# A change to a kernel

A Trainium2 kernel in raw Bass. Each change is traced through the code before it is run; then its result is given, and at the end why.

## The inputs

From the reference program:

~~~python
D_MODEL = 1024
BATCH = 1
SEQ = 1024
DEPTH = 1
CHUNK = 64
HEAD_DIM = 64
PLE_DIM = 256
EPS = 1e-6
A_HEADS = 8
A_KV_HEADS = 2
A_GROUP = A_HEADS // A_KV_HEADS
A_WINDOW = 128
A_BAND_CHUNKS = A_WINDOW // CHUNK
A_WIDTH = A_HEADS * HEAD_DIM
A_QKV = (A_HEADS + 2 * A_KV_HEADS) * HEAD_DIM
B_HEADS = 16
B_HEAD_DIM = 64
B_WIDTH = B_HEADS * B_HEAD_DIM
B_GROUPS = 2
B_STATE = 128
B_CONV = 4
B_XBC = B_WIDTH + 2 * B_GROUPS * B_STATE
B_IN = B_WIDTH + B_XBC + B_HEADS
C_HEADS = 8
C_WIDTH = C_HEADS * HEAD_DIM
C_LEFT_CHUNKS = 8
C_BAND_CHUNKS = C_LEFT_CHUNKS + 1
C_REL_FUTURE = CHUNK - 1
C_REL_PAST = 256
C_REL_SIZE = C_REL_FUTURE + C_REL_PAST + 1
C_QKV = 3 * C_WIDTH
MIX_WIDTH = A_WIDTH + B_WIDTH + C_WIDTH
IN_WIDTH = A_QKV + B_IN + C_QKV
PEER_HEADS = 8
PEER_KEYS = 128
PEER_EXPERTS = PEER_KEYS * PEER_KEYS
PEER_KEY_DIM = 256
PEER_TOPK = 16
PEER_TOKEN_BLOCK = 128
kernel_name = "hybrid_stream_swa_ssd_chunkrel_peer"
~~~

The reference program's inputs, by name, type and shape:

~~~text
x: float32 [1, 1024, 1024]
p: float32 [1, 1, 1024, 256]
mix_norm: float32 [1, 1024]
w_in: float32 [1, 1024, 4880]
a_q_norm: float32 [1, 64]
a_k_norm: float32 [1, 64]
a_sinks: float32 [1, 8]
a_out_norm: float32 [1, 512]
b_conv_w: float32 [1, 4, 1536]
b_conv_b: float32 [1, 1536]
b_dt_bias: float32 [1, 16]
b_a_log: float32 [1, 16]
b_d: float32 [1, 16]
b_out_norm: float32 [1, 1024]
c_q_norm: float32 [1, 64]
c_k_norm: float32 [1, 64]
c_rel_bias: float32 [1, 8, 320]
c_out_norm: float32 [1, 512]
w_out: float32 [1, 2048, 1024]
ffn_norm: float32 [1, 1024]
peer_w_query: float32 [1, 1024, 2048]
peer_sub_keys: float32 [1, 8, 2, 128, 128]
peer_u: float32 [1, 16384, 1024]
peer_v: float32 [1, 16384, 1024]
ple_norm: float32 [1, 1024]
ple_w_gate: float32 [1, 1024, 1024]
ple_w_proj: float32 [1, 256, 1024]
~~~

## The kernel

This version passes the check below. Parts that the changes do not touch are left out, as marked.

~~~python
from contextlib import ExitStack
import numpy as np
import concourse.bass as bass
from concourse import mybir
F32 = mybir.dt.float32
U32 = mybir.dt.uint32
ALU = mybir.AluOpType
ACT = mybir.ActivationFunctionType
AX = mybir.AxisListType
P = 128
SEQ, D = 1024, 1024
TILES = SEQ // P
DCH = D // P
CHUNK, HD = 64, 64
# ... lines 15 to 35 left out
RW, UNIT, WCH = 3, 512, 4
RU, RV, Q = 7, 9, 4
STEPS = P // Q
MORE_U, MORE_V = 4, 4
KEPT = 2
GROW_U, GROW_V = 742, 702
# ... lines 42 to 46 left out
PART = 2 * TOPK
SEG_PARTS = 4
PARTS = KK // PART
BEHIND = PART + LAG
SLOTS = SEQ + BEHIND
LAST = TILES - 1
CLASSES = 4
CLASS = P // CLASSES
CLASS_ROWS = PART // CLASSES
QUARTER = D // Q
# ... lines 57 to 72 left out
    at = [((i + 0.5) / len(steps), n, i) for n, steps in enumerate(lists) for i in range(len(steps))]
# ... lines 74 to 84 left out
    for n, (_, t) in enumerate(c_items(g, half)):
# ... lines 86 to 118 left out
def c_steps(g):
    out = []
    for half in range(2):
        items, units = c_items(g, half), c_units(g, half)
        ahead = 3
# ... lines 124 to 175 left out
def front_steps(g):
# ... lines 177 to 188 left out
    mixed = [("y_t", which, t, 0) for which in "ac" for t in tiles_of(g)]
# ... lines 190 to 217 left out
    last = own_o(1, (1, 3))
# ... lines 219 to 227 left out
def slot_steps(n):
    t, h, s = n // KK, n // TOPK % PH, n % TOPK
    out = [("slot", n)]
    k, at = divmod(n - TOP_AT, TOPK)
    k += 2
    if 2 <= k < TILES * PH and 0 <= at <= 10 and at % 2 == 0:
        out.append(("top", k, at // 2))
    if 2 <= k < TILES * PH and at == 15:
        out.append(("g_exp", k))
    if 2 <= k - 1 < TILES * PH and at == 4:
        out.append(("g_norm", k - 1))
    if n == 1:
        out.append(("g_norm", 1))
    if t < LAST and h == 6 and s == 8 and through_hbm(t + 1):
        out.append(("un_in", t + 1))
    if n < SEQ and n % PART == PART - 1:
        out.append(("gelu", n // PART))
    if t < LAST and h == PH - 1 and s == TOPK - 1:
        out.append(("un", t + 1))
    if PART < n <= SEQ + 3 and n % PART == 3:
        out.append(("weigh", n // PART - 1))
    done = n - P - BEHIND
    if done % P == 0 and done >= 0:
        out.append(("add", done // P))
    out += class_steps(n)
    row = n + 3 - BEHIND
    if 0 <= row < SEQ and row % (EDGE * Q) == 0:
        out.append(("spread", row // (EDGE * Q)))
    return out
def gate_steps(t):
    return [("g_in", t), ("g_root", t), ("g_p", t), ("g_t", t, 0), ("g_t", t, 1), ("g_mm", t, 0), ("g_mm", t, 1), ("g_sig", t),
# ... lines 259 to 271 stand in the diff
    return divmod(begun, CLASS_ROWS) if t == LAST and begun >= 0 else (None, 0)
FRONT_SPANS = [(26, 229), (229, 481), (481, 733)]
GATE_AT = [740 + 38 * t for t in range(LAST)]
def slot_time(n):
    full = BEHIND
# ... lines 277 to 279 left out
def beside_slots():
    todo = {}
    def put(n, step):
        todo.setdefault(n, []).append(step)
    late = query_steps(0, [2, 3])
    for n, steps in zip(SECOND_AT, second_tile()):
        for step in steps:
            put(n, step)
    for i, step in enumerate(late):
        put(18 + 8 * i // len(late), step)
# ... lines 290 to 292 left out
        n, first, last = begin, slot_time(begin), slot_time(end)
        for step, c in zip(steps, cost):
# ... lines 295 to 298 left out
    put(1, ("rows", 0))
    for m in range(1, TILES * PARTS):
        put(m * PART + 25, ("rows", m))
    for m in range(TILES * PARTS):
        put(m * PART + PART + 6, ("w_turn", m))
    for t, n in enumerate(GATE_AT):
        for i, step in enumerate(gate_steps(t)):
            put(n + (4 if n < SEQ else 6) * i, step)
    put(SLOTS - 56, ("g_in", LAST))
    put(SLOTS - 52, ("g_p", LAST))
    put(SLOTS - 32, ("l_ple",))
# ... lines 310 to 315 left out
def by_scalar(kind, t):
    return t < LAST if kind == "g_t" else t >= (1 if kind == "n2_t" else GT)
# ... lines 318 to 321 left out
class Bank:
    def __init__(self, place, before, waits, begin, done):
        self.place, self.n, self.waits, self.begin, self.done = place, before, waits, begin, done
class BankPlan:
    def __init__(self):
        self.filled, self.copied, self.banks, self.used = {}, {}, {}, {}
        self.last, self.held, self.turn = {}, {}, 0
    def take(self, key, pool, width, copies, counted=True, hold=False):
        free = [b for b in pool if b not in self.held.values()]
        places = [(b,) for b in free] if width == 1 else [(b, b + 1) for b in free if b % 2 == 0 and b + 1 in free]
        place = min(places, key=lambda banks: (max(self.used.get(b, -1) for b in banks), banks))
        name = "b" + "".join(str(b) for b in place)
        waits = sorted({self.last[b] for b in place if b in self.last})
# ... lines 335 to 348 left out
def plan_banks():
# ... lines 350 to 358 left out
    for n, step in order:
# ... lines 360 to 398 left out
        elif kind in ("a_s", "c_s"):
# ... lines 400 to 407 left out
            plan.release(("a_out", at[0]))
        elif kind == "c_v" and at[2] == 0:
            plan.take(("c_out", at[0], at[1]), pool, 1, GT, counted=False, hold=True)
        elif kind == "c_o":
# ... lines 412 to 418 stand in the diff
            plan.take(step, pool, 1, 4 if kind in ("n1_t", "y_t", "n2_t", "g_t") and by_scalar(kind, t) else singles[kind] + (step == ("g_p", LAST)))
        if n < BEHIND:
            at_acc = sorted({plan.last[b] for b in (4, 5) if b in plan.last})
        if n < 0:
# ... lines 423 to 430 left out
class Trunk:
    def __init__(self, nc, ctx, io):
# ... lines 433 to 436 left out
        self.bank = plan.banks
# ... lines 438 to 442 left out
        self.ps = ctx.enter_context(nc.psum_tensor("ps", [P, 8, 512], F32))
        two = lambda b: self.ps[:, b:b + 2, :].rearrange("p k n -> p (k n)")
        self.place = {f"b{b}": self.ps[:, b, :] for b in range(8)}
        self.place.update({f"b{b}{b + 1}": two(b) for b in range(0, 8, 2)})
# ... lines 447 to 453 left out
        self.mix_gain, self.ffn_gain, self.out_gain, self.ple_gain, self.qk_gain, self.sink, rows, taps, self.conv_bias, wdt = self.const_parts()
        self.rows = rows.rearrange("p (j h) -> p j h", h=B_HEADS)
# ... lines 456 to 460 left out
        self.u_ring = sb("u_ring", [P, RU, D])
# ... lines 462 to 528 left out
        self.fT = cut(14336, 1024).rearrange("p (c n) -> p c n", n=P)
        self.gate = cut(15360, 1024)
        self.g_square = cut(16384, 1024)
        self.hg = cut(17408, 2048).rearrange("p (b n) -> p b n", n=D)
        self.p_tok = cut(19456, PLE)
        self.p_T = cut(19712, PLE).rearrange("p (c n) -> p c n", n=P)
# ... lines 535 to 548 stand in the diff
        self.z_late = cut(18432, 2048).rearrange("p (t n) -> p t n", n=B_WIDTH)
        self.seg_early = [self.v_ring[:, 2 * t:2 * t + 2, :] for t in range(GT)]
        self.rs = sb("rs", [P, TILES])
        self.spread = sb("spread", [P, 32 + 2 * EDGE * Q * 32])
        self.wT = sb("wT", [P, PART])
# ... lines 554 to 575 left out
        self.stream = dram("stream", (SEQ, D))
        self.after = dram("after", (SEQ, D))
# ... lines 578 to 590 left out
        for g in range(GROUPS):
# ... lines 592 to 596 left out
            for i, step in enumerate(ends):
                if g * UNITS + i in self.turn_of:
                    self.block_end.setdefault(step, []).append(self.turn_of[g * UNITS + i])
        sem = lambda name: ctx.enter_context(nc.semaphore(name))
        used = sorted({b.place for b in self.bank.values()})
# ... lines 602 to 609 left out
        self.hg_in = [sem(f"hg{b}_in") for b in range(2)]
        self.h_in = [sem(f"h{b}_in") for b in range(2)]
        (self.consts_in, self.row_in, self.tile_here, self.tile_held, self.h_out, self.scores_taken, self.consts_made, self.a_dist, self.ext_made,
# ... lines 613 to 619 left out
         self.idx_full, self.best_full, self.gexp_full, self.gates_full, self.u_free, self.v_free, self.gelu_full, self.weights_full,
         self.spread_full, self.sum_full, self.after_out, self.wg_in, self.p_in, self.g_root, self.g_rs, self.g_done,
         self.late_made, self.late_sum, self.late_here, self.late_own, self.late_T_full, self.late_square, self.late_folded, self.late_root,
         self.late_rs_full, self.late_ple, self.late_mm, self.late_sig, self.late_done, self.stored) = (sem(name) for name in (
# ... lines 624 to 631 left out
            "idx_full best_full gexp_full gates_full u_free v_free gelu_full weights_full "
            "spread_full sum_full after_out wg_in p_in g_root g_rs g_done "
            "late_made late_sum late_here late_own late_T_full late_square late_folded late_root "
            "late_rs_full late_ple late_mm late_sig late_done stored").split())
    def const_parts(self):
        at, parts = 0, []
        for n in CONSTS.values():
            parts.append(self.consts[:, at:at + n])
            at += n
        return parts
    def u_slot(self, n):
        if n < GROW_U:
            return self.u_ring[:, n % RU, :], self.u_in[n % RU], n // RU * 16 + 16
        turn, slot = divmod(n - GROW_U, RU + MORE_U)
# ... lines 646 to 651 stand in the diff
        return self.kept[t - LAST + KEPT] if LAST - KEPT <= t < LAST else self.hg[:, t % 2, :]
    def c_logits_of(self, no):
        return self.third_logits if no % 3 == 2 else self.c_logits[:, no % 3, :]
    def z_of(self, g):
        return self.z_late if g else self.z_early
# ... lines 657 to 663 left out
    def block_src(self, u):
        g, i = divmod(u, UNITS)
# ... lines 666 to 669 left out
    def v_slot(self, n):
        if n < GROW_V:
            return self.v_ring[:, n % RV, :], self.v_in[n % RV], n // RV * 16 + 16
        turn, slot = divmod(n - GROW_V, RV + MORE_V)
        if slot < MORE_V:
            return self.v_more[:, slot, :], self.v_in[RV + slot], turn * 16 + 16
        return self.v_ring[:, slot - MORE_V, :], self.v_in[slot - MORE_V], (GROW_V // RV + turn) * 16 + 16
def sync_program(nc, sp, k, io):
    x = io["x"][0]
    rows = lambda ap, t: ap[t * P:(t + 1) * P, :]
    pitch = C_NEAR + P
    every = k.c_bias_all.rearrange("q (h m) -> q h m", h=C_HEADS)
    def filled(key):
        b = k.bank[key]
        sp.wait_ge(k.filled[b.place], b.n + 1)
    def copied(key):
        b = k.bank[key]
        sp.wait_ge(k.copied[b.place], b.done)
# ... lines 688 to 706 left out
    def load_x(t):
        sp.dma_start(k.x_in[:, t % 2, :], rows(x, t)).then_inc(k.x_here[t % 2], 16)
# ... lines 709 to 732 left out
    def before_out(g):
# ... lines 734 to 737 left out
        for lt in range(GT):
            sp.dma_start(k.h_of(g * GT + lt), rows(x, g * GT + lt)).then_inc(k.h_in[lt], 16)
# ... lines 740 to 742 left out
    def keep_tiles(g):
        for t in filter(through_hbm, tiles_of(g)):
            for c in range(2):
                copied(("o", g, c, t % GT))
            sp.dma_start(rows(k.stream, t), k.h_of(t)).then_inc(k.h_out, 16)
# ... lines 748 to 756 left out
    def stream_in(t):
        sp.wait_ge(k.h_out, 16 * (t // GT))
        if t < LAST:
# ... lines 760 to 762 left out
        sp.dma_start(k.tile_io[:, t % 2, :], rows(k.stream, t)).then_inc(k.tile_here, 16)
    def gate_weights():
        for lt in range(GT):
            filled(("q_s", LAST - GT + 1 + lt, QUERY_UNITS - 1))
        sp.dma_start(k.wg, io["ple_w_gate"][0].rearrange("(c p) n -> p c n", p=P)).then_inc(k.wg_in, 16)
        sp.dma_start(k.wp, io["ple_w_proj"][0].rearrange("(c p) n -> p c n", p=P)).then_inc(k.wg_in, 16)
    def gate_tile(t):
        if t:
            filled(("g_p", t - 1))
        sp.dma_start(k.p_tok, rows(io["p"][0, 0], t)).then_inc(k.p_in, 16)
        if t < LAST - KEPT:
            sp.wait_ge(k.after_out, 16 * (t + 1))
            if t >= 2:
                sp.wait_ge(k.stored, 16 * (t - 1))
            sp.dma_start(k.hg[:, t % 2, :], rows(k.after, t)).then_inc(k.hg_in[t % 2], 16)
    def store(t):
        sp.wait_ge(k.g_done, t + 1)
# ... lines 780 to 788 stand in the diff
        if step == ("p", 0, "aq", 1):
            keep_bias_rows()
        elif step == ("p", 0, "ck", 1):
            repeat_bias_rows()
        elif step == ("x", 0, 5):
# ... lines 794 to 830 left out
        elif kind == "add" and at[0] < LAST - KEPT:
            sp.wait_ge(k.sum_full, at[0] + 1)
            sp.dma_start(rows(k.after, at[0]), k.tile_io[:, at[0] % 2, :]).then_inc(k.after_out, 16)
# ... lines 834 to 844 left out
    sp.wait_ge(k.stored, 16 * (LAST + CLASSES * Q))
def gpsimd_program(nc, pool, k, io):
# ... lines 847 to 863 left out
    def front_gone():
        pool.wait_ge(k.tile_held, GROUPS - 1)
        pool.wait_ge(k.h_out, 16 * (GROUPS - 1))
        for lt in range(GT):
            b = k.bank["q_s", LAST - GT + 1 + lt, QUERY_UNITS - 1]
            pool.wait_ge(k.copied[b.place], b.done)
    def gather_u(n):
# ... lines 871 to 875 left out
        if n >= GROW_U + MORE_U:
            pool.wait_ge(k.u_free, n - RU - MORE_U + 1)
        elif RU <= n < GROW_U:
            pool.wait_ge(k.u_free, n - RU + 1)
        row, here, _ = k.u_slot(n)
        nc.gpsimd.indirect_dma_start(row, None, io["peer_u"][0],
                                     bass.IndirectOffsetOnAxis(ap=k.idx_u[:, t % 2, j:j + 1], axis=0)).then_inc(here, 16)
    def gather_v(n):
        m, r = divmod(n, PART)
        column = r % Q * (PART // Q) + r // Q
        if r == 0:
            b = k.bank["rows", m]
            pool.wait_ge(k.copied[b.place], b.done)
        if n == KEPT_QUERY:
            b = k.bank["p", 0, "q0", GT - 1]
            pool.wait_ge(k.filled[b.place], b.n + 1)
        if n >= GROW_V + MORE_V:
            pool.wait_ge(k.v_free, (n - RV - MORE_V) // Q + 1)
        elif RV <= n < GROW_V:
            pool.wait_ge(k.v_free, (n - RV) // Q + 1)
        row, here, _ = k.v_slot(n)
# ... lines 897 to 904 left out
def scalar_program(nc, act, k):
    chain = Chain(act, k.act_link)
    act_fn = nc.scalar.activation
    def filled(key):
        b = k.bank[key]
        act.wait_ge(k.filled[b.place], b.n + 1)
        return b, k.place[b.place], k.copied[b.place]
    def copied(key):
        b = k.bank[key]
        act.wait_ge(k.copied[b.place], b.done)
# ... lines 915 to 971 left out
        last = k.sq_no[g, "aq" if kind == "a" else kind, GT - 1]
        act.wait_ge(k.sq_sum, last + 1)
        at, n = dict(a=(0, 20), ck=(20, 16), cq=(36, 16))[kind]
# ... lines 975 to 980 left out
        _, ps, copied_ = filled(("a_k", g))
# ... lines 982 to 984 left out
        _, ps, copied_ = filled(("a_turn", t))
# ... lines 986 to 988 left out
        _, ps, copied_ = filled(("c_turn", t, kind))
# ... lines 990 to 1002 left out
        _, ps, copied_ = filled(key)
# ... lines 1004 to 1006 left out
        part = k.a_sink[:, t % GT, :]
        act_fn(part, part, ACT.Exp, scale=-1.0).then_inc(k.se_exp, 1)
# ... lines 1009 to 1012 left out
        part = k.c_logits_of(o)[:, 0:len(c_keys(t)) * P]
        act_fn(part, part, ACT.Exp, bias=k.c_neg[:, lt, i:i + 1], scale=-1.0, accum_out=k.c_sum[:, lt, i:i + 1]).then_inc(k.c_p_full, 1)
    def x_copy(g, c):
        _, ps, copied_ = filled(("x", g, c))
# ... lines 1017 to 1032 left out
    def dt_soft(g):
        if g == 0:
            act.wait_ge(k.consts_in, 16)
            act_fn(k.rows[:, 1, :], k.rows[:, 1, :], ACT.Exp).then_inc(k.rows_ready, 1)
# ... lines 1037 to 1039 left out
    def cs(g):
        b, ps, copied_ = filled(("cs", g))
# ... lines 1042 to 1047 left out
        act.wait_ge(copied_, b.done)
        act_fn(k.to_end[:], k.to_end[:], ACT.Exp).then_inc(k.tables_full, 1)
    def z(t, u):
        _, ps, copied_ = filled(("z", t, u))
# ... lines 1052 to 1058 left out
        for i, part in enumerate(parts):
# ... lines 1060 to 1062 left out
        for i, part in enumerate(parts):
            act_fn(part, part, ACT.Copy, scale=k.ms[:, 2 + i:3 + i]).then_inc(k.yn_full, 1)
    def b_seg_part(t, i):
        g, lt = divmod(t, GT)
        b, ps, copied_ = filled(("b_seg", t, i))
# ... lines 1068 to 1077 left out
        if i == SEG_PARTS - 1:
            act.wait_ge(copied_, b.done)
# ... lines 1080 to 1094 left out
    def b_turn(t, c):
        b, ps, copied_ = filled(("b_turn", t, c))
        copied(("y_t", "b", t - GT, 1))
        act.wait_ge(copied_, b.begin + 1)
        scale_heads(k.y_b[:, t % GT, c * B_HALF:(c + 1) * B_HALF], ps, k.rows[:, 2, :], c * 8).then_inc(copied_, 1)
    def b_off(t, c):
        _, ps, copied_ = filled(("b_off", t, c))
        scale_heads(k.xend[:, c * B_HALF:(c + 1) * B_HALF], ps, k.from_start, t % GT * B_HEADS + c * 8).then_inc(copied_, 1)
    def b_cb(t):
        b, ps, copied_ = filled(("b_cb", t))
# ... lines 1105 to 1115 left out
        at = 6 + t % GT
# ... lines 1117 to 1136 left out
        _, ps, copied_ = filled(("q_t", t, u))
        act_fn(k.qT[:, t % GT, :], ps, ACT.Copy).then_inc(copied_, 1)
    def q_s(t, u):
        _, ps, copied_ = filled(("q_s", t, u))
# ... lines 1141 to 1148 left out
    def gelu(m):
        act.wait_ge(k.u_free, (m + 1) * PART)
        part = k.dots[:, m // PARTS % 2, m % PARTS * PART:(m % PARTS + 1) * PART]
        act_fn(part, part, ACT.Gelu).then_inc(k.gelu_full, 1)
    def w_turn(m):
        _, ps, copied_ = filled(("w_turn", m))
        act_fn(k.wT[:], ps[:, 0:PART], ACT.Copy).then_inc(copied_, 1)
    def rows_of_values(m):
        _, ps, copied_ = filled(("rows", m))
# ... lines 1158 to 1162 left out
        _, ps, copied_ = filled(key)
# ... lines 1164 to 1172 left out
        at = dict(a=0, b=4 + 4 * half, c=12)[which]
        copy_scaled(("y_t", which, t, half), k.yT[:, at:at + 4, t % GT * P:(t % GT + 1) * P], k.out_gain[:, at:at + 4])
    def g_t(t, half):
        four = slice(4 * half, 4 * half + 4)
        copy_scaled(("g_t", t, half), k.fT[:, four, :], k.ple_gain[:, four])
    spread = k.spread[:, 32:].rearrange("k (b c q m) -> k b c q m", b=2, c=EDGE, q=Q)
    def spread_weights(b):
        copied(("w_turn", b * EDGE * Q // PART))
# ... lines 1181 to 1184 left out
        for s in range(Q):
            own = slice(s * PART, (s + 1) * PART)
            src = k.wT[own, :].rearrange("k (q c) -> k c q", q=Q)[:, b % 2 * EDGE:(b % 2 + 1) * EDGE, :]
            act_fn(spread[own, b % 2, :, :, s], src, ACT.Copy).then_inc(k.spread_full, 1)
    def g_root(t):
        if t < LAST - KEPT:
# ... lines 1191 to 1195 left out
        chain.link(act_fn(k.g_square, k.sum_of(t), ACT.Square, accum_out=k.g_ms[:, 0:1]))
        root(k.g_ms[:, 0:1], D).then_inc(k.g_root, 1)
    def g_p(t):
        _, ps, copied_ = filled(("g_p", t))
        if t < LAST:
            act_fn(k.p_T, ps[:, 0:PLE].rearrange("p (c n) -> p c n", n=P), ACT.Copy).then_inc(copied_, 1)
            return
        for c in range(PLE // P):
            by_class = k.p_T[:, c, :].rearrange("p (x j i) -> p j x i", x=CLASSES, j=Q)
            act_fn(by_class, ps[:, c * P:(c + 1) * P].rearrange("p (j x i) -> p j x i", x=CLASSES, j=Q), ACT.Copy).then_inc(copied_, 1)
    def g_sig(t):
        b, ps, copied_ = filled(("g_mm", t))
# ... lines 1208 to 1210 left out
        act_fn(k.gate, ps, ACT.Sigmoid, scale=k.g_ms[:, 0:1]).then_inc(copied_, 1)
    def class_square(e):
# ... lines 1213 to 1216 left out
        act_fn(k.late_junk, k.late_rows[e % 2], ACT.Square, accum_out=k.late_ms[:, e:e + 1]).then_inc(k.late_square, 1)
    def class_root(e):
        act.wait_ge(k.late_folded, e + 1)
        act_fn(k.late_rs[:, e:e + 1], k.late_turned[e % 2][:, 0:1], ACT.Sqrt, bias=k.eps[:, 0:1], scale=1.0 / D).then_inc(k.late_root, 1)
        act_fn(k.late_idle[:, e:e + 1], k.eps[:, 0:1], ACT.Sigmoid)
# ... lines 1222 to 1229 stand in the diff
        if kind == "n1":
            n1(*at)
        elif kind == "n1_r":
            n1_scale(*at)
# ... lines 1234 to 1305 left out
        elif kind == "rows":
# ... lines 1307 to 1311 left out
        elif kind == "g_root":
            g_root(*at)
        elif kind == "g_p":
            g_p(*at)
        elif kind == "g_sig":
# ... lines 1317 to 1326 stand in the diff
    heads = lambda ap, d=HD: ap.rearrange("p (h d) -> p h d", d=d)
    spread_heads = lambda ap, n: ap.unsqueeze(2).broadcast_to([P, n, HD])
    by_tile = lambda ap: ap.rearrange("p (t h) -> p t h", h=B_HEADS)
    row_of = lambda j: k.rows[:, j:j + 1, :].broadcast_to([P, GT, B_HEADS])
    def filled(key):
        b = k.bank[key]
        dve.wait_ge(k.filled[b.place], b.n + 1)
        return b, k.place[b.place], k.copied[b.place]
    def copied(key):
        b = k.bank[key]
        dve.wait_ge(k.copied[b.place], b.done)
# ... lines 1338 to 1345 left out
    def make_a_bias():
# ... lines 1347 to 1350 left out
        early, late = k.dist[0:CHUNK], k.dist[CHUNK:P]
        chain.link(nc.vector.memset(early[:, 2 * P - CHUNK:2 * P], -NEG))
        chain.link(nc.vector.memset(early[:, 0:CHUNK], -NEG))
        nc.vector.memset(late[:, 0:2 * CHUNK], -NEG).then_inc(k.a_dist, 1)
# ... lines 1355 to 1359 left out
    def inverse(rooted, count, part, done):
        dve.wait_ge(rooted, count)
        nc.vector.reciprocal(part, part).then_inc(done, 1)
# ... lines 1363 to 1365 left out
        _, ps, copied_ = filled(("n1_t", t, half))
# ... lines 1367 to 1369 left out
    def square_sums(g, unit):
        for lt in range(GT):
            b = k.bank["p", g, unit, lt]
            at, n = dict(akv=(lt * 10 + 8, 2), aq=(lt * 10, 8), ck=(20 + lt * 8, 8), cq=(36 + lt * 8, 8))[unit]
            dve.wait_ge(k.copied[b.place], b.begin + 1)
# ... lines 1375 to 1378 left out
        at, n = dict(a=(0, 20), ck=(20, 16), cq=(36, 16))[kind]
# ... lines 1380 to 1394 left out
        _, ps, copied_ = filled(("a_s", t, p))
# ... lines 1396 to 1412 left out
    def a_o(t):
# ... lines 1414 to 1421 left out
        tt(heads(k.y_a[:, lt, :]), heads(k.place[b.place]), spread_heads(total, A_HEADS), ALU.mult).then_inc(k.copied[b.place], 1)
# ... lines 1423 to 1428 left out
        _, ps, copied_ = filled(("c_s", g, half, no))
# ... lines 1430 to 1437 left out
    def c_o(g, half):
# ... lines 1439 to 1443 left out
        for lt in range(GT):
            ins = tt(heads(k.y_c[:, lt, half * 256:(half + 1) * 256]), heads(k.place[b.place][:, lt * 256:(lt + 1) * 256]),
                     spread_heads(k.c_sum[:, lt, half * 4:half * 4 + 4], 4), ALU.mult)
            ins.then_inc(k.copied[b.place], 1)
# ... lines 1448 to 1457 left out
        _, ps, copied_ = filled(("dt", g))
# ... lines 1459 to 1475 left out
        b, ps, copied_ = filled(("cs", g))
# ... lines 1477 to 1480 left out
        at = t % GT * B_HEADS + c * 8
        return spread_heads(table[:, at:at + 8], 8)
    def b_turn(t, c):
        _, ps, copied_ = filled(("b_turn", t, c))
        cols = slice(c * B_HALF, (c + 1) * B_HALF)
        tt(heads(k.xdt[:, cols]), heads(ps), of_heads(k.dt, t, c), ALU.mult).then_inc(copied_, 1)
        if t < GT:
            tt(heads(k.y_b[:, t % GT, cols]), heads(ps), spread_heads(k.rows[:, 2, c * 8:c * 8 + 8], 8), ALU.mult).then_inc(copied_, 1)
    def b_cb(t):
        _, ps, copied_ = filled(("b_cb", t))
        tt(heads(k.cbm, P), heads(ps[:, 2 * P:4 * P], P), k.tri[:].unsqueeze(1).broadcast_to([P, B_GROUPS, P]), ALU.mult).then_inc(copied_, 1)
    def b_off(t, c):
        g, o = t // GT, t * B_GROUPS + c
        b, ps, copied_ = filled(("b_off", t, c))
# ... lines 1495 to 1503 left out
        part = k.seg_of(t)[:, c * 8:c * 8 + 8, :]
        tt(part, part, k.cbm[:, c * P:(c + 1) * P].unsqueeze(1).broadcast_to([P, 8, P]), ALU.mult).then_inc(k.m_full, 1)
        dve.wait_ge(copied_, b.done)
# ... lines 1507 to 1512 left out
        _, ps, copied_ = filled(("b_diag", t, c))
# ... lines 1514 to 1516 left out
        _, ps, copied_ = filled(("b_state", t, c))
        dve.wait_ge(k.state_full, t * B_GROUPS + c + 1)
        part = k.state[:, c * B_HALF:(c + 1) * B_HALF]
# ... lines 1520 to 1527 left out
        _, ps, copied_ = filled(("y_t", which, t, half))
        lt = t % GT
        at = dict(a=0, b=4 + 4 * half, c=12)[which]
# ... lines 1531 to 1533 left out
        _, ps, copied_ = filled(("o", g, c, lt))
# ... lines 1535 to 1540 left out
        _, ps, copied_ = filled(("n2_t", t, half))
# ... lines 1542 to 1550 left out
    def top(kk, step):
# ... lines 1552 to 1582 left out
        else:
            par, at = kk // PH % 2, kk % PH * TOPK
            if kk >= 2 * PH:
                b = k.bank["rows", (kk - 2 * PH) // 2]
                dve.wait_ge(k.filled[b.place], b.n + 1)
# ... lines 1588 to 1595 left out
        at = kk % PH * TOPK
        ts(k.gates[:, kk // PH % 2, at:at + TOPK], k.gexp[:], k.gsum[:, 0:1], None, ALU.mult).then_inc(k.gates_full, 1)
    def keep_un(t):
# ... lines 1599 to 1602 left out
        if t:
            dve.wait_ge(k.u_free, t * KK)
        else:
            dve.wait_ge(k.row_gain_in, 16)
            for place, count in k.un_before:
                dve.wait_ge(k.copied[place], count)
        dve.wait_ge(k.n2_rs, t + 1)
        stt(k.un_ps, k.tile_io[:, t % 2, :], k.rs[:, t:t + 1], k.gain_row[:], ALU.mult, ALU.mult).then_inc(k.un_kept, 1)
    def dot(n):
        t, j = divmod(n, KK)
        row, here, count = k.u_slot(n)
# ... lines 1614 to 1616 left out
        nc.vector.tensor_tensor_reduce(out=row, in0=row, in1=k.un_ps, scale=1.0, scalar=0.0, op0=ALU.mult, op1=ALU.add,
                                       accum_out=k.dots[:, t % 2, j:j + 1]).then_inc(k.u_free, 1)
    def weigh(m):
        dve.wait_ge(k.gelu_full, m + 1)
        dve.wait_ge(k.gates_full, 2 * (m + 1))
        if m >= PARTS:
            b = k.bank["w_turn", m - PARTS]
            dve.wait_ge(k.filled[b.place], b.n + 1)
        t, part = m // PARTS, slice(m % PARTS * PART, (m % PARTS + 1) * PART)
        tt(k.weights[:, part], k.dots[:, t % 2, part], k.gates[:, t % 2, part], ALU.mult).then_inc(k.weights_full, 1)
    def add_values(t):
        dve.wait_ge(k.v_free, (t + 1) * STEPS)
        dve.wait_ge(k.un_kept, t + 1)
        if t == LAST - KEPT:
            dve.wait_ge(k.tile_held, GROUPS - 1)
            dve.wait_ge(k.h_out, 16 * (GROUPS - 1))
            for lt in range(GT):
                filled(("q_s", LAST - GT + 1 + lt, QUERY_UNITS - 1))
# ... lines 1635 to 1641 stand in the diff
        nc.vector.tensor_copy(k.late_fold[:, CLASS:].rearrange("p (q m) -> p q m", m=CLASS),
                              k.late_fold[:, 0:CLASS].unsqueeze(1).broadcast_to([P, Q - 1, CLASS])).then_inc(k.late_made, 1)
    def class_base():
        dve.wait_ge(k.v_free, TILES * STEPS - PART // Q)
        dve.wait_ge(k.un_kept, TILES)
        dve.wait_ge(k.stored, 16 * LAST)
        for half in range(2):
            cols = half_of(half)
            tt(k.hg[:, LAST % 2, cols], k.acc_ps[:, cols], k.tile_io[:, LAST % 2, cols], ALU.add).then_inc(k.late_sum, 1)
    def class_sum(e):
        dve.wait_ge(k.v_free, TILES * STEPS - (CLASSES - 1 - e) * CLASS_ROWS // Q)
        if e:
            dve.wait_ge(k.late_own, e)
        for half in range(2):
            cols = half_of(half)
            dve.wait_ge(k.late_sum, 2 * e + 1 + half)
            tt(k.hg[:, LAST % 2, cols], k.acc_ps[:, cols], k.hg[:, LAST % 2, cols], ALU.add).then_inc(k.late_sum, 1)
    def class_turned(e):
        dve.wait_ge(k.late_here, e + 1)
        tt(k.late_T[:, e], k.late_turned[e % 2].rearrange("p (c n) -> p c n", n=CLASS),
           k.ple_gain.unsqueeze(2).broadcast_to([P, DCH, CLASS]), ALU.mult).then_inc(k.late_T_full, 1)
    def class_out(e):
        dve.wait_ge(k.late_sig, e + 1)
        dve.wait_ge(k.late_ple, 1)
        gate = k.late_gate[:, e, :]
        chain.link(tt(gate, k.place[k.bank["l_ple",].place][:, e * QUARTER:(e + 1) * QUARTER], gate, ALU.mult))
        tt(k.late_out[:, e, :], k.late_rows[e % 2], gate, ALU.add).then_inc(k.late_done, 1)
    def g_t(t, half):
        _, ps, copied_ = filled(("g_t", t, half))
        tt(k.fT[:, half * 4:half * 4 + 4, :], ps.rearrange("p (c n) -> p c n", n=P),
           k.ple_gain[:, half * 4:half * 4 + 4].unsqueeze(2).broadcast_to([P, 4, P]), ALU.mult).then_inc(copied_, 1)
    def g_out(t):
        b, ps, copied_ = filled(("g_ple", t))
        copied(("g_mm", t))
        tt(k.gate, ps, k.gate, ALU.mult).then_inc(copied_, 1)
        dve.wait_ge(copied_, b.done)
        tt(k.sum_of(t), k.sum_of(t), k.gate, ALU.add).then_inc(k.g_done, 1)
    for step in whole_program(LATER["DVE"]):
# ... lines 1680 to 1748 left out
        elif kind == "slot" and at[0] < SEQ:
# ... lines 1750 to 1760 left out
        elif kind == "l_made":
            class_tables()
        elif kind == "l_base":
            class_base()
        elif kind == "l_sum":
# ... lines 1766 to 1772 stand in the diff
def tensor_program(nc, pe, k):
    mm, turn = nc.tensor.matmul, nc.tensor.transpose
    ident = k.ident[:]
    centres = k.spread
    def open_(key):
        b = k.bank[key]
        for place, count in b.waits:
            pe.wait_ge(k.copied[place], count)
        return again(key)
    def again(key):
        b = k.bank[key]
        return k.place[b.place], k.filled[b.place]
    def copied(key):
        b = k.bank[key]
        pe.wait_ge(k.copied[b.place], b.done)
# ... lines 1788 to 1797 left out
    def n1_t(t, half):
        pe.wait_ge(k.xn_full, t + 1)
        ps, filled = open_(("n1_t", t, half))
# ... lines 1801 to 1804 left out
    def project(g, unit, half):
        if unit == "akv":
# ... lines 1807 to 1810 left out
            for lt, t in enumerate(tiles_of(g)):
                ps, filled = open_(("p", g, unit, lt))
                for c in range(DCH):
                    last = mm(ps[:, 0:2 * P], k.uT[:, c, cols(t)], w[:, c, :], start=(c == 0), stop=(c == DCH - 1))
# ... lines 1815 to 1820 left out
        for lt, t in enumerate(tiles_of(g)):
            ps, filled = again(("p", g, unit, lt)) if half else open_(("p", g, unit, lt))
# ... lines 1823 to 1843 left out
        ps, filled = open_(("a_k", g))
# ... lines 1845 to 1850 left out
        ps, filled = open_(("a_turn", t))
# ... lines 1852 to 1856 left out
        ps, filled = open_(("c_turn", t, kind))
# ... lines 1858 to 1866 left out
        ps, filled = open_(("a_s", t, p))
# ... lines 1868 to 1876 left out
        ps, filled = open_(("a_t", t, p))
# ... lines 1878 to 1885 left out
        ps, _ = open_(("a_out", t)) if p == 0 else again(("a_out", t))
# ... lines 1887 to 1901 left out
        ps, filled = open_(("y_t", which, t, half))
# ... lines 1903 to 1909 left out
        ps, filled = open_(("c_s", g, half, no))
# ... lines 1911 to 1918 left out
        ps, filled = open_(("c_u", g, half, u))
# ... lines 1920 to 1929 left out
        ps, _ = again(("c_out", g, half)) if u else open_(("c_out", g, half))
# ... lines 1931 to 1939 left out
        ps, filled = open_(("x", g, c))
# ... lines 1941 to 1946 left out
        ps, filled = open_(("dt", g))
# ... lines 1948 to 1954 left out
        ps, filled = open_(("cs", g))
# ... lines 1956 to 1961 left out
        ps, filled = open_(("b_seg", t, i))
# ... lines 1963 to 1969 left out
        ps, filled = open_(("b_turn", t, c))
# ... lines 1971 to 1974 left out
        ps, filled = open_(("b_cb", t))
# ... lines 1976 to 1987 left out
        ps, filled = open_(("b_off", t, c))
# ... lines 1989 to 1991 left out
        ps, filled = open_(("b_diag", t, c))
# ... lines 1993 to 1999 left out
        ps, filled = open_(("b_state", t, c))
# ... lines 2001 to 2003 left out
        ps, filled = open_(("z", t, u))
# ... lines 2005 to 2034 left out
        ps, filled = again(("o", t // GT, c, t % GT)) if part else open_(("o", t // GT, c, t % GT))
# ... lines 2036 to 2043 left out
        ps, filled = open_(("n2_t", t, half))
# ... lines 2045 to 2050 left out
        ps, filled = open_(("q_t", t, u))
# ... lines 2052 to 2057 left out
        ps, filled = open_(("q_s", t, u))
# ... lines 2059 to 2068 left out
        ps, filled = open_(("rows", m))
# ... lines 2070 to 2072 left out
        ps, filled = open_(("w_turn", m))
        turn_part(ps, k.weights[:, m % PARTS * PART:(m % PARTS + 1) * PART]).then_inc(filled, 1)
    def values(t, c):
        if c % EDGE == 0:
            pe.wait_ge(k.spread_full, Q * ((t * STEPS + c) // EDGE + 1))
# ... lines 2078 to 2082 left out
        if c == 0:
            if t:
                pe.wait_ge(k.sum_full, t)
            else:
                for place, count in k.acc_before:
                    pe.wait_ge(k.copied[place], count)
# ... lines 2089 to 2091 left out
        for half in range(2):
            for j in range(Q):
                row, _, _ = k.v_slot(t * P + c * Q + j)
# ... lines 2095 to 2100 left out
        ps, filled = open_(("g_p", t))
# ... lines 2102 to 2104 left out
    def g_t(t, half):
        if t < LAST - KEPT:
# ... lines 2107 to 2109 left out
        ps, filled = open_(("g_t", t, half))
# ... lines 2111 to 2114 left out
    def g_mm(t, half):
        if half == 0:
            pe.wait_ge(k.wg_in, 32)
            copied(("g_t", t, 0))
            open_(("g_mm", t))
        ps, filled = again(("g_mm", t))
        for c in range(DCH):
            if half == 0 and c == DCH // 2:
                copied(("g_t", t, 1))
            last = mm(ps[:, half * 512:(half + 1) * 512], k.fT[:, c, :], k.wg[:, c, half * 512:(half + 1) * 512],
                      start=(c == 0), stop=(c == DCH - 1))
        if half:
            last.then_inc(filled, 1)
    def g_ple(t, half):
        if half == 0:
            copied(("g_p", t))
            open_(("g_ple", t))
        ps, filled = again(("g_ple", t))
# ... lines 2133 to 2137 left out
    quarter = lambda q: slice(q * QUARTER, (q + 1) * QUARTER)
    own_rows = lambda q: slice(q * CLASS, (q + 1) * CLASS)
    def class_ple():
        pe.wait_ge(k.wg_in, 32)
        copied(("g_p", LAST))
        ps, _ = open_(("l_ple",))
        for e in range(CLASSES):
            for c in range(PLE // P):
                for q in range(Q):
                    last = mm(ps[own_rows(q), quarter(e)], k.p_T[:, c, own_rows(e)], k.wp[:, c, quarter(q)],
                              start=(c == 0), stop=(c == PLE // P - 1))
        last.then_inc(k.late_ple, 1)
    def class_turn(e):
        f = k.hg[:, LAST % 2, :]
        order = k.late_order[:, own_rows(e)]
# ... lines 2153 to 2182 stand in the diff
        if kind == "n1_t":
            n1_t(*at)
        elif kind == "p1":
            first_query(*at)
        elif kind == "p":
# ... lines 2188 to 2283 left out
def weight_blocks(w_in, w_out, w_query):
    rows = WCH * P
# ... lines 2286 to 2289 left out
    for at in [0, c0 + C_WIDTH, c0, c0 + 2 * C_WIDTH]:
# ... lines 2291 to 2322 left out
~~~

## The check

Each version is built for the chip and then run in the instruction-level simulator with its race detector on. The run must end, and the outputs must be finite and agree with the reference within bounds. A version can fail by a data race, a semaphore race, a deadlock, NaN or inf, wrong values, a read of memory that it has not written, or a refusal by the build. The simulator fills memory that was never written with NaN and refuses most reads of bytes that still belong to an earlier tile.

## Change 1, to the kernel above

~~~diff
--- before.py
+++ after.py
@@ -259,13 +259,21 @@
             ("g_ple", t, 0), ("g_ple", t, 1), ("g_out", t)]
 def class_steps(n):
     out, done = [], n - BEHIND - (SEQ - PART) + 1
-    if n == SEQ:
-        out.append(("l_made",))
+    e, row = divmod(done, CLASS_ROWS)
     if done == 0:
-        out.append(("l_base",))
-    if done > 0 and done % CLASS_ROWS == 0:
-        e = done // CLASS_ROWS - 1
-        out += [("l_sum", e), ("l_turn", e), ("l_mm", e), ("l_sig", e), ("l_out", e)]
+        out += [("l_made",), ("l_base",)]
+    if done > 0 and row == 0:
+        ahead = e - 2
+        if ahead >= 0:
+            out += [("l_mm", ahead, 1)]
+        out += [("l_sum", e - 1)]
+        if ahead >= 0:
+            out += [("l_sig", ahead), ("l_out", ahead)]
+        out += [("l_turn", e - 1)]
+    if e > 0 and row == CLASS_ROWS // 2:
+        out += [("l_mm", e - 1, 0)]
+    if e == CLASSES:
+        out += [("l_mm", e - 1, 0), ("l_mm", e - 1, 1), ("l_sig", e - 1), ("l_out", e - 1)]
     return out
 def class_of_step(t, c):
     begun = (c - (STEPS - PART // Q)) * Q
@@ -412,7 +420,7 @@
             plan.release(("c_out", at[0], at[1]))
         elif kind in ("g_mm", "g_ple") and at[1] == 0:
             plan.take((kind, at[0]), pool, 2, 1)
-        elif step in (("l_ple",), ("l_mm", 0)):
+        elif step in (("l_ple",), ("l_mm", 0, 0)):
             plan.take(step, pool, 2, 1, hold=True)
         elif kind in singles:
             t = at[1] if kind == "y_t" else at[0]
@@ -535,14 +543,13 @@
         self.v_more = cut(19968, MORE_V * D).rearrange("p (b n) -> p b n", n=D)
         self.u_more = [cut(10240 + b * D, D) for b in range(MORE_U)]
         self.kept = [cut(19968 + (MORE_V + b) * D, D) for b in range(KEPT)]
-        late = lambda slot: self.u_ring[:, slot, :]
-        self.late_order, self.late_fold = late(0)[:, 0:P], late(0)[:, P:2 * P]
-        self.late_ms, self.late_rs = late(0)[:, 2 * P:2 * P + CLASSES], late(0)[:, 2 * P + CLASSES:2 * P + 2 * CLASSES]
-        self.late_idle = late(0)[:, 2 * P + 2 * CLASSES:2 * P + 3 * CLASSES]
-        self.late_junk = late(0)[:, 512:512 + QUARTER]
-        self.late_T = late(1).rearrange("p (x c n) -> p x c n", x=CLASSES, n=CLASS)
-        self.late_gate = late(2).rearrange("p (x n) -> p x n", x=CLASSES)
-        self.late_out = late(3).rearrange("p (x n) -> p x n", x=CLASSES)
+        tables = self.hg[:, 0, :]
+        self.late_order, self.late_fold = tables[:, 0:P], tables[:, P:2 * P]
+        self.late_ms, self.late_rs, self.late_idle = (tables[:, 2 * P + i * CLASSES:2 * P + (i + 1) * CLASSES] for i in range(3))
+        self.late_junk = tables[:, 512:512 + QUARTER]
+        self.late_T = self.fT.rearrange("p c n -> p (c n)").rearrange("p (x c n) -> p x c n", x=CLASSES, n=CLASS)
+        self.late_gate = self.gate.rearrange("p (x n) -> p x n", x=CLASSES)
+        self.late_out = self.g_square.rearrange("p (x n) -> p x n", x=CLASSES)
         self.late_turned = [self.ps[:, 6, b * QUARTER:(b + 1) * QUARTER] for b in range(2)]
         self.late_rows = [self.ps[:, 7, b * QUARTER:(b + 1) * QUARTER] for b in range(2)]
         self.z_early = self.v_ring[:, 4:4 + GT, :]
@@ -646,6 +653,8 @@
         if slot < MORE_U:
             return self.u_more[slot], self.u_in[RU + slot], turn * 16 + 16
         return self.u_ring[:, slot - MORE_U, :], self.u_in[slot - MORE_U], (GROW_U // RU + turn) * 16 + 16
+    def class_home(self, e, q):
+        return self.out[LAST * P:, q * QUARTER:(q + 1) * QUARTER].rearrange("(j x i) n -> x j i n", j=Q, x=CLASSES)[e]
     def h_of(self, t):
         return self.tile_io[:, t, :] if t < GT else self.h[:, t % GT, :]
     def sum_of(self, t):
@@ -780,9 +789,8 @@
         sp.dma_start(rows(k.out, t), k.sum_of(t)).then_inc(k.stored, 16)
     def store_class(e):
         sp.wait_ge(k.late_done, e + 1)
-        for q in range(Q):
-            own = rows(k.out, LAST)[:, q * QUARTER:(q + 1) * QUARTER].rearrange("(j x i) n -> x j i n", j=Q, x=CLASSES)[e]
-            sp.dma_start(own, k.late_out[q * CLASS:(q + 1) * CLASS, e, :]).then_inc(k.stored, 16)
+        for q in range(Q if e < CLASSES - 1 else Q // 2):
+            sp.dma_start(k.class_home(e, q), k.late_out[q * CLASS:(q + 1) * CLASS, e, :]).then_inc(k.stored, 16)
     begin()
     for step in whole_program(LATER["SP"]):
         kind, *at = step
@@ -1222,8 +1230,12 @@
     def class_sigmoid(e):
         act.wait_ge(k.late_mm, e + 1)
         act.wait_ge(k.late_rs_full, e + 1)
-        mixed = k.place[k.bank["l_mm", 0].place][:, e * QUARTER:(e + 1) * QUARTER]
+        mixed = k.place[k.bank["l_mm", 0, 0].place][:, e * QUARTER:(e + 1) * QUARTER]
         act_fn(k.late_gate[:, e, :], mixed, ACT.Sigmoid, scale=k.late_rs[:, e:e + 1]).then_inc(k.late_sig, 1)
+    def store_second_half(e):
+        act.wait_ge(k.late_done, e + 1)
+        for q in range(Q // 2, Q):
+            act.dma_start(k.class_home(e, q), k.late_out[q * CLASS:(q + 1) * CLASS, e, :]).then_inc(k.stored, 16)
     act.wait_ge(k.consts_made, 6)
     for step in whole_program(LATER["ACT"]):
         kind, *at = step
@@ -1317,10 +1329,12 @@
             g_sig(*at)
         elif kind == "l_turn":
             class_square(*at)
-        elif kind == "l_mm":
-            class_root(*at)
+        elif kind == "l_mm" and at[1] == 0:
+            class_root(at[0])
         elif kind == "l_sig":
             class_sigmoid(*at)
+        elif step == ("l_out", CLASSES - 1):
+            store_second_half(*at)
 def vector_program(nc, dve, k):
     chain = Chain(dve, k.dve_link)
     tt, ts, stt = nc.vector.tensor_tensor, nc.vector.tensor_scalar, nc.vector.scalar_tensor_tensor
@@ -1635,7 +1649,7 @@
         place = k.sum_of(t) if t >= LAST - KEPT else k.tile_io[:, t % 2, :]
         tt(place, k.acc_ps, k.tile_io[:, t % 2, :], ALU.add).then_inc(k.sum_full, 1)
     def class_tables():
-        dve.wait_ge(k.u_free, SEQ)
+        dve.wait_ge(k.stored, 16 * LAST)
         nc.vector.tensor_copy(k.late_order.rearrange("p (x j i) -> p x j i", x=CLASSES, j=Q),
                               k.ident[:].rearrange("p (j x i) -> p x j i", x=CLASSES, j=Q)).then_inc(k.late_made, 1)
         chain.link(nc.vector.tensor_reduce(k.late_fold[:, 0:CLASS], k.ident[:].rearrange("p (q m) -> p m q", q=Q), axis=AX.X, op=ALU.add))
@@ -1766,7 +1780,7 @@
             class_sum(*at)
         elif kind == "l_turn":
             class_turned(*at)
-        elif kind == "l_mm":
+        elif kind == "l_mm" and at[1] == 0:
             inverse(k.late_root, at[0] + 1, k.late_rs[:, at[0]:at[0] + 1], k.late_rs_full)
         elif kind == "l_out":
             class_out(*at)
@@ -2153,30 +2167,35 @@
         if e == 0:
             pe.wait_ge(k.late_made, 2)
             pe.wait_ge(k.u_free, SEQ)
-        if e >= 2:
-            pe.wait_ge(k.late_root, e - 1)
-            pe.wait_ge(k.late_done, e - 1)
+        if e:
+            pe.wait_ge(k.late_root, e)
         pe.wait_ge(k.late_sum, 2 * e + 3)
         for c in range(DCH):
             if c == DCH // 2:
                 pe.wait_ge(k.late_sum, 2 * e + 4)
             last = mm(k.late_turned[e % 2][:, c * CLASS:(c + 1) * CLASS], f[:, c * P:(c + 1) * P], order, start=True, stop=True)
         last.then_inc(k.late_here, 1)
+        if e:
+            pe.wait_ge(k.late_done, e)
         for q in range(Q):
             last = mm(k.late_rows[e % 2][own_rows(q)], order, f[:, quarter(q)], start=True, stop=True)
         last.then_inc(k.late_own, 1)
-    def class_mix(e):
-        if e == 0:
-            open_(("l_mm", 0))
-        pe.wait_ge(k.late_T_full, e + 1)
-        ps, _ = again(("l_mm", 0))
-        for c in range(DCH):
+    def class_mix(e, part):
+        if (e, part) == (0, 0):
+            open_(("l_mm", 0, 0))
+        if part == 0:
+            pe.wait_ge(k.late_T_full, e + 1)
+            if e:
+                pe.wait_ge(k.late_sig, e)
+        ps, _ = again(("l_mm", 0, 0))
+        for c in range(part * DCH // 2, (part + 1) * DCH // 2):
             for q in range(Q):
                 last = mm(ps[own_rows(q), quarter(e)], k.late_T[:, e, c, :], k.wg[:, c, quarter(q)], start=(c == 0), stop=(c == DCH - 1))
-            if c == 3:
+            if c == 1:
                 pe.wait_ge(k.late_square, e + 1)
                 mm(k.late_turned[e % 2][:, 0:1], k.late_fold, k.late_ms[:, e:e + 1], start=True, stop=True).then_inc(k.late_folded, 1)
-        last.then_inc(k.late_mm, 1)
+        if part:
+            last.then_inc(k.late_mm, 1)
     pe.wait_ge(k.consts_made, 6)
     for step in whole_program(LATER["PE"]):
         kind, *at = step
~~~

### Trace

**Step 1. Hunks in order.**
- `class_steps`: `l_made` moves to done 0. `l_mm` becomes two steps (part 0, part 1), and the l_* steps are reordered.
- `plan_banks`: the held two-bank key is now `("l_mm", 0, 0)`.
- Trunk: tables go to `hg[:, 0]`, `late_T` to `fT`, `late_gate` to `gate`, `late_out` to `g_square`.
- `class_home`: the DRAM view of the last tile. `store_class` leaves two quarters of class 3 to ACT.
- ACT: new bank key, `store_second_half`, root only at part 0.
- DVE: `class_tables` waits `stored` instead of `u_free`; inverse only at part 0.
- PE: waits in `class_turn` and `class_mix` change, the loop is halved, and the fold moves to c == 1.

**Step 2. The step list.** CLASS_ROWS = 32/4 = 8.
- done 0: made, base.
- done 8: e=1, ahead=-1, so sum0, turn0.
- done 12: mm(0,0).
- done 16: mm(0,1), sum1, sig0, out0, turn1.
- done 20: mm(1,0).
- done 24: mm(1,1), sum2, sig1, out1, turn2.
- done 28: mm(2,0).
- done 32: mm(2,1), sum3, sig2, out2, turn3, mm(3,0), mm(3,1), sig3, out3.

Every class gets each step once. Negative done gives e < 0, which meets neither `done > 0` nor `e > 0`. `if e == CLASSES` has no row test, so it would repeat at done 33 to 39. done 32 is n = SEQ + BEHIND = SLOTS; the loop bound is not printed, and nothing printed needs a later slot. The per-engine `LATER` tables are also left out.

**Step 3. New homes: who used those bytes last?** In floats, `u_more` covers 10240 to 14336, fT 14336 to 15360, gate to 16384, g_square to 17408, hg to 19456, and `v_more` begins at 19968. No gather ring overlaps. `z_late` overlaps hg row 1 but belongs to the front.
hg[:, 0] holds tiles 0, 2 and 4; tiles 5 and 6 use `kept`; tile 7 uses hg[:, 1]. `class_tables` does `dve.wait_ge(k.stored, 16 * LAST)`, 112, which is all seven tile stores, so the read of hg[:, 0] by store 4 is over.
Stores follow `g_done` 7, which is g_out(6) on DVE, after g_ple(6) and therefore after g_mm(6) read fT. g_square of tile 6 precedes `g_root`, already awaited. Does tile 7 use these buffers through the ordinary gate? Only `g_in` and `g_p` are put for LAST; they touch p_tok and p_T.

**Step 4. Do the other engines see that release?** ACT first writes `late_junk` and `late_ms` after PE's class product (lines 1213 to 1216, the wait itself, are left out). PE passes `late_made` 2, which follows DVE's wait. `late_gate` is written after `late_mm`, which follows `late_T_full` from DVE. Both orders are carried by semaphores. Within the tables: order 0 to 128, fold 128 to 256, three fours to 268, junk 512 to 768. These are disjoint.

**Step 5. The dropped `u_free` wait.** The tables no longer lie in u_ring, so only PSUM still depends on it. `class_turn(0)` keeps `pe.wait_ge(k.u_free, SEQ)`, which ends the dots before banks 6 and 7 are written. Later steps follow in PE order.

**Step 6. Bank 6.** PE writes turned[e%2] and the fold column; DVE reads in `class_turned`, ACT in `class_root`. PSUM collisions are by bank and quadrant, as the Trainium skill's PSUM page states, so the other half of the bank counts as well.
turn(1) waits `late_root` 1, so root(0) has read. class_turned(0) ended before mm(0,0), by `late_T_full` 1. The fold at mm(0,0), c == 1, is after T_full 1 too. For turn(3): root 3, T_full 3. DVE class_turned(e) starts after turn(e), which is after root(e-1), so DVE and ACT never meet there.

**Step 7. Bank 7.** rows(e) waits `late_done` e, so out(e-1) has read; square(e-1) was awaited in mix(e-1) by `late_square` e. square(e) on ACT needs rows(e), which follows out(e-1), so it cannot meet that DVE read. out(e) needs sig(e), behind square(e) in ACT order with the fold chain between them. The old waits at e-1 became stricter waits.

**Step 8. The l_mm banks.** Two 256-column quarters share a bank. Does mix(1,0) write while ACT reads quarter 0? `if e: pe.wait_ge(k.late_sig, e)` closes it: late_sig 1 at e=1, 3 at e=3. Does a `start` of a new class clear an open group? mm(e-1,1) finishes c 4 to 7 before mm(e,0). The fold and the value matmuls between the parts lie in banks 6 and 4/5, and has_written is cleared per bank, so the half sum survives. `start` occurs at c=0 only, `stop` at c=7. part 0 covers range(0,4), part 1 range(4,8).

**Step 9. Accumulator and hg[:, 1].** class_sum(e) waits `v_free` 250 + 2e, and `late_own` e before rewriting f. turn(e) still follows the values of that slot and waits late_sum 2e+4, so PE stays held until DVE has read banks 4 and 5. mm(ahead,1), placed ahead of it, does not touch those banks.

**Step 10. Deadlock at done 16.** PE: mm(0,1), then turn1 needs root 1 (ACT, done 12) and late_sum 5 and 6. DVE: sum1 needs v_free 252 and late_own 1, both earlier; out0 needs late_sig 1, from late_mm 1 and rs_full 1. PE's turn1 then waits late_done 1, and DVE's out0 does not need turn1. class_turned(1) comes after out0 and needs late_here 2, incremented before the late_done wait.
At done 32, mm(3,0) needs late_sig 3 from sig2, which needs late_mm 3 from mm(2,1), already issued. root3, inverse3, sig3, out3 then run in line. No cycle.

**Step 11. Bank plan.** `l_ple` is put at SLOTS-32, which is done 0, and holds one pair. l_mm is now taken at done 12 instead of 8, and `open_` under the same new key waits for the earlier readers. ACT reads that key. PE's dispatch of `l_mm` is left out; `class_mix` now needs two arguments.

**Step 12. Stores.** SP issues 4+4+4+2, ACT 2: 16, plus seven, 23 × 16 = 368, which equals `16 * (LAST + CLASSES * Q)`. Could the shared semaphore let a wait pass early? The DMA page warns of partial counts with two DMAs in flight. The final wait asks for the full total, and the wait at 112 precedes any class store, because those need late_done. ACT is an allowed HWDGE issuer. Its stores wait `late_done` 4 and read [32, 256] into [4, 8, 256], the shapes of before. q 2 and 3 are disjoint from SP's 0 and 1.

**Step 13. Weighing.** No fault found. The riskiest new access is mix(e,0) writing a bank that the sigmoid reads, closed by `pe.wait_ge(k.late_sig, e)`; next is the table write over hg[:, 0], closed by the `stored` wait. Remaining doubt lies in `LATER`, the loop bound and the unprinted dispatch. The forecast is that the version passes.

Verdict before the run: it passes the check (chance of passing: 84 in 100).

### Result

The version passed the check. It also gave the right result on a Trainium2 chip.

## Why change 1 passed

A near version failed with a data race:

~~~text
PsumBankConflict: PSUM bank conflict (core 0): PE WRITE(ps) and the earlier Activation READ(ps) both use PSUM bank 2, partitions 0-31, and nothing orders them: the earlier instruction is Activation instruction #1867 and engine PE is only synchronized with Activation instructions through #1866.
Prior Instruction I-12081 : ACT Activation wait:S[late_rs_full]>=1 out=[dt.float32@front_set+15360:[[26118, 128], [1, 256]]] in=[dt.float32@ps_set+1024:[[4096, 128], [1, 256]], 0, dt.float32@front_set+17668:[[26118, 128], [1, 1]], 0] func=ActivationFunctionType.Sigmoid  update:S[late_sig]++1
[cut]
~~~

From that version to this one:

~~~diff
--- before.py
+++ after.py
@@ -269,8 +269,6 @@
         out += [("l_sum", e - 1)]
         if ahead >= 0:
-            out += [("l_sig", ahead)]
+            out += [("l_sig", ahead), ("l_out", ahead)]
         out += [("l_turn", e - 1)]
-        if ahead >= 0:
-            out += [("l_out", ahead)]
     if e > 0 and row == CLASS_ROWS // 2:
         out += [("l_mm", e - 1, 0)]
@@ -2170,7 +2168,6 @@
             pe.wait_ge(k.late_made, 2)
             pe.wait_ge(k.u_free, SEQ)
-        if e >= 2:
-            pe.wait_ge(k.late_root, e - 1)
-            pe.wait_ge(k.late_done, e - 1)
+        if e:
+            pe.wait_ge(k.late_root, e)
         pe.wait_ge(k.late_sum, 2 * e + 3)
         for c in range(DCH):
@@ -2179,4 +2176,6 @@
             last = mm(k.late_turned[e % 2][:, c * CLASS:(c + 1) * CLASS], f[:, c * P:(c + 1) * P], order, start=True, stop=True)
         last.then_inc(k.late_here, 1)
+        if e:
+            pe.wait_ge(k.late_done, e)
         for q in range(Q):
             last = mm(k.late_rows[e % 2][own_rows(q)], order, f[:, quarter(q)], start=True, stop=True)
@@ -2187,4 +2186,6 @@
         if part == 0:
             pe.wait_ge(k.late_T_full, e + 1)
+            if e:
+                pe.wait_ge(k.late_sig, e)
         ps, _ = again(("l_mm", 0, 0))
         for c in range(part * DCH // 2, (part + 1) * DCH // 2):
~~~

Class 0 and class 1 of the mix share PSUM bank 2: `quarter(e)` is 256 columns and a bank holds 512 fp32. A PE write and an ACT read of one bank and quadrant must be ordered even at disjoint columns (the PSUM skill page and the message agree). The risky pair is `class_mix(1, 0)` against `class_sigmoid(0)`. The direct guard is `if e: pe.wait_ge(k.late_sig, e)`.

The near version lacked it. Its message names an ACT Sigmoid reading `ps_set+1024`, 256 wide, with `update:S[late_sig]++1`, and a PE write to bank 2. The writer's instruction is cut; likely it is the first matmul of `class_mix(1, 0)`. There `late_T_full` 2 reached PE before DVE's `l_out` had waited on `late_sig`, and `if e >= 2` gave class 1 no `late_done` wait.

The passing version orders the pair in two more ways. `l_out` now stands before `l_turn`, so on DVE the `late_sig` wait precedes `class_turned(1)`. Also, `pe.wait_ge(k.late_done, e)` in `class_turn(1)` implies the sigmoid has ended. Whether either alone would pass is not run. Class 3 after class 2, in the next bank, is covered alike.

The trace in hindsight. The forecast was right. Step 8 decided it, naming the pair and the wait, though it missed that `late_done` and the new DVE order also order it.

Step 2 is false in "done 32 is n = SEQ + BEHIND = SLOTS": n = done + BEHIND + SEQ - 33, so done 32 is SLOTS - 1. Step 11 is false in "SLOTS-32, which is done 0": done 0 is SLOTS - 33, and SLOTS - 32 is done 1.

Recounted and right: `late_sum` 5 and 6, `v_free` 252, stores 23 × 16 = 368.

Steps 2, 4 and 11 rested partly on left-out lines: the loop bound, `LATER`, the wait in `class_square`, PE's dispatch. The pass settles those doubts for this version.

To carry over. When a matmul group is split or moved earlier, list every reader of its PSUM bank, including other columns in the same quadrant, and find a wait that carries each read's completion to PE before the next group's first write.
